# A change to a kernel

A Trainium2 kernel in raw Bass. Each change is traced through the code before it is run; then its result is given, and at the end why.

## The inputs

From the reference program:

~~~python
D_MODEL = 1024
BATCH = 1
SEQ = 1024
DEPTH = 1
GRID_W = 64
CTX_LEN = 256
D_MIX = D_MODEL
F_WIDTH = D_MIX // 4
N_FGROUPS = 4
FGROUP_DIM = F_WIDTH // N_FGROUPS
SSD_WIDTH = D_MIX - F_WIDTH
SSD_HEAD_DIM = 64
SSD_HEADS = SSD_WIDTH // SSD_HEAD_DIM
SSD_GROUPS = 4
HEADS_PER_GROUP = SSD_HEADS // SSD_GROUPS
D_STATE = 128
BC_WIDTH = SSD_GROUPS * D_STATE
CONV_DIM = SSD_WIDTH + 2 * BC_WIDTH
D_CONV = 7
CHUNK = 128
XBC_OFF = F_WIDTH + SSD_WIDTH
IN_WIDTH = XBC_OFF + CONV_DIM + 2 * SSD_HEADS
D_FF = -(-8 * D_MODEL // (3 * 256)) * 256
N_MOD = 6
EPS = 1e-6
DEPTH_2 = 2
N_MIXERS = 2
N_ATTN_LAYERS = (DEPTH_2 + 1) // 2
N_POOL_LAYERS = DEPTH_2 // 2
N_HEADS = 16
QK_NOPE_DIM = 64
QK_ROPE_DIM = 32
V_HEAD_DIM = 64
Q_LORA_RANK = 256
KV_LORA_RANK = 128
ROPE_THETA = 10000.0
Q_BLOCK = 128
POOL_WINDOWS = (2, 4, 8, 16)
N_POOL_GROUPS = 4
POOL_GROUP_DIM = D_MODEL // N_POOL_GROUPS
N_EXPERT_GROUPS = 8
EXPERTS_PER_GROUP = 8
TOP_K_IN_GROUP = 2
D_EXPERT = 256
LN_EPS = 1e-5
def setup_inputs(seed=0):
    out = dict(first_inputs(seed))
    for name, value in second_inputs(seed + 1).items():
        if name != "x":
            out[name + "_2"] = value
    return out
def setup_inputs(seed=0):
    import zlib
    import numpy as np
    out = dict(_drawn_inputs(seed))
    spreads = {}
    factors = {'ctx': 3.363,
     'b_ada': 2.746,
     'conv_b': 6.462,
     'd_skip': 7.714,
     'mla_q_norm_2': 8.0,
     'mla_kv_norm_2': 8.0,
     'pool_b_2': 3.255,
     'moe_b_grp_2': 21.82,
     'moe_b_exp_2': 24.087}
    for name, (base, spread) in spreads.items():
        noise = np.random.default_rng([zlib.crc32(name.encode()), seed]).standard_normal(out[name].shape)
        drawn = base * np.exp(spread * noise) if base else spread * noise
        out[name] = __import__('jax').numpy.asarray(drawn.astype(out[name].dtype))
    for name, factor in factors.items():
        out[name] = (out[name] * factor).astype(out[name].dtype)
    return out
~~~

## The kernel

This version passes the check below. Parts that the changes do not touch are left out, as marked.

~~~python
from contextlib import ExitStack
import numpy as np
import concourse.bass as bass
from concourse import mybir
F32 = mybir.dt.float32
F32R = mybir.dt.float32r
I32 = mybir.dt.int32
U32 = mybir.dt.uint32
BF16 = mybir.dt.bfloat16
ALU = mybir.AluOpType
ACT = mybir.ActivationFunctionType
AX = mybir.AxisListType
ds = bass.ds
P = 128
L = 1024
D = 1024
LC = 256
NT = L // P
NTC = LC // P
KD = D // P
# ... lines 21 to 45 left out
NE = 64
# ... lines 47 to 59 left out
C_ID, C_UP, C_LO, C_SUP, C_NEG, C_IOTA, C_TOK, C_CB, C_SB, C_FREQ = 0, 128, 256, 384, 512, 640, 768, 784, 912, 1040
# ... lines 61 to 68 left out
COL_GSSD, COL_QN, COL_KVN, COL_CB, COL_LN = 32, 38, 40, 41, 41 + NCV
# ... lines 70 to 120 left out
def keep_busy(pe, K, bank, count):
    for _ in range(count):
        pe.matmul(K.ps[bank][:, :], K.cst[:, C_ID:C_ID + P], K.cst[:, 0:512], start=True, stop=True)
def modulation(nc, K, A):
    NTT = NT + NTC
    with ExitStack() as ctx:
# ... lines 127 to 137 left out
        mm, ev, tr, ok = K.sem("ada_mm"), K.sem("ada_ev"), K.sem("ada_tr"), K.sem("ada_ok")
        ss, rs, junk = sb("ss", [P, NTT]), sb("rs", [P, NTT]), sb("junk", [P, D])
        x_in = [K.sem(f"ada_x{t}") for t in range(NTT)]
        sq, var, root, inv, scaled_a, scaled_v, turned, out_a, out_v, ab = (
            K.sem("ada_" + n) for n in ("sq", "var", "root", "inv", "scaleda", "scaledv", "turned", "outa", "outv", "ab"))
        ones_ok, copied = K.sem("ada_ones"), K.sem("ada_copied")
# ... lines 144 to 152 left out
        ident = K.cst[:, C_ID:C_ID + P]
# ... lines 154 to 289 left out
    K.wz = flat[:, 0:6 * L].rearrange("p (k n) -> p k n", k=KD)
    K.wu = flat[:, 6 * L:8 * L].rearrange("p (k n) -> p k n", k=KD)
    K.late = [flat[:, 10 * L:12 * L], flat[:, 12 * L:14 * L]]
    K.z_in, K.u_in, K.dt_in, K.g_in = (K.sem("pj_" + n) for n in ("z_in", "u_in", "dt_in", "g_in"))
# ... lines 294 to 300 left out
def projections(nc, K, A):
    w_dram = A["w_in"][0].rearrange("(k p) n -> p k n", p=P)
    XF, XFc, HT, HTc, ZT = K.XF, K.XFc, K.HT, K.HTc, K.ZT
    V = XF[:, 10:14, :].rearrange("p a b -> p (a b)").rearrange("p (t n) -> p t n", n=512)
    HH, HHc, HL, HLc = K.HH, K.HHc, K.HL, K.HLc
    ps = K.ps
# ... lines 307 to 309 left out
    with ExitStack() as ctx:
        def sb(n, s, d=F32):
            return ctx.enter_context(nc.sbuf_tensor("pj_" + n, s, d))
        with nc.sbuf_tensor("pj_zh1", [P, KD, 256], F32R) as under:
            zh1 = under
        wbuf = sb("w", [P, 2, KD, P])
        with nc.sbuf_tensor("pj_zh0", [P, KD, 512], F32R) as under:
            zh = [under, zh1]
        with nc.sbuf_tensor("pj_uh", [P, KD, 256], F32R) as under:
# ... lines 319 to 331 left out
        with nc.sbuf_tensor("pj_dT", [P, 3 * P], F32) as turned:
# ... lines 333 to 340 left out
        mm = [K.sem(f"pj_mm{s}") for s in range(2)]
# ... lines 342 to 354 left out
        ident = K.cst[:, C_ID:C_ID + P]
        GATES = [(K.G1, 0, 1, 0, 6), (K.G1, 1, 1, 1, 7), (K.G2, 0, 2, 2, 6), (K.G2, 1, 2, 3, 7)]
        with nc.Block() as block:
# ... lines 358 to 622 left out
            def _(dve):
# ... lines 624 to 644 left out
                turned = ps[6][:, 0:3 * P].rearrange("p (u j n) -> p j u n", u=3, j=4)
# ... lines 646 to 754 left out
def ssd(nc, K, A):
    XF, XFc, TOK, ps, cst = K.XF, K.XFc, K.TOK, K.ps, K.cst
    Y = XF[:, 0:6, :].rearrange("p a b -> p (a b)").rearrange("p (t n) -> p t n", n=SW)
    K.Y = Y
    ident = cst[:, C_ID:C_ID + P]
# ... lines 760 to 802 left out
        K.v_back, K.z_back = K.sem("sd_vback"), K.sem("sd_zback")
# ... lines 804 to 1005 left out
def mixer_output(nc, K, A):
    Y, ZT, V, HT, X, ps = K.Y, K.ZT, K.V, K.HT, K.X, K.ps
    ident = K.cst[:, C_ID:C_ID + P]
    wo = K.XF[:, 6:14, :]
    NJ = SW // P
    with ExitStack() as ctx:
# ... lines 1012 to 1027 left out
        (wo_in, four, gat, sq, sqd, rt, inv, nrm, tr, eva, evv, f_ev, mm, cpy, sq2, var2, rt2, fin, addd) = (K.sem("mo_" + n) for n in (
            "woin", "four", "gat", "sq", "sqd", "rt", "inv", "nrm", "tr", "eva", "evv", "fev", "mm", "cpy", "sq2", "var2", "rt2", "fin", "addd"))
        K.x_out = [K.sem(f"mo_xout{t}") for t in range(NT)]
        with nc.Block() as block:
# ... lines 1032 to 1093 left out
            def _(act):
# ... lines 1095 to 1125 left out
                for g in range(0, 2 * NJ, 2):
                    act.wait_ge(tr, g + 1)
                    act.activation(HT[:, 2 + g // 2, 0:512], ps[4 + g % 4][:, :], ACT.Identity,
                                   scale=K.cols[:, COL_GSSD + g // 2:COL_GSSD + g // 2 + 1], bias=0.0).then_inc(eva, 1)
# ... lines 1130 to 1220 left out
def gate_up(nc, K, A, xreg, xreg_r):
    ps, X = K.ps, K.X
    ident = K.cst[:, C_ID:C_ID + P]
    UNITS = 2 * NPAIR
    w_dram = [A[name][0].rearrange("(k p) n -> p k n", p=P) for name in ("w_gate", "w_up")]
    with ExitStack() as ctx:
        def sb(n, s, d=F32):
            return ctx.enter_context(nc.sbuf_tensor("gu_" + n, s, d))
        with nc.sbuf_tensor("gu_er", [P, 8, 512], F32R, align_bytes=LINE) as under:
            er = under
        early = ctx.enter_context(nc.sbuf_tensor("gu_e", [P, 8, 512], F32, align_bytes=LINE))
        full11, full21 = early[:, 0:4, :], early[:, 4:8, :]
        with nc.sbuf_tensor("gu_f", [P, 4, 4, 512], F32) as under:
# ... lines 1234 to 1257 left out
        K.gu_silud = silud
# ... lines 1259 to 1278 left out
        with nc.Block() as block:
# ... lines 1280 to 1348 left out
            def _(act):
                act.wait_ge(var, 1)
                act.activation(rs[:, :], ss[:, :], ACT.Sqrt).then_inc(root, 1)
                def evict(g):
                    k, h = tile_group(g)
                    act.wait_ge(tr, g + 1)
                    act.activation(hi[g // 4][:, k % 4, :], turned_bank(g), ACT.Identity, scale=K.A2[:, k:k + 1],
                                   bias=K.B2[:, k:k + 1]).then_inc(b_hi, 1)
# ... lines 1357 to 1405 left out
            def _(dve):
                dve.tensor_scalar(ss[:, :], ss[:, :], 1.0 / D, EPS, ALU.mult, ALU.add).then_inc(var, 1)
                dve.wait_ge(root, 1)
# ... lines 1409 to 1436 left out
                def combine(u, i):
                    m, out = u % 2, (gate, mid)[u % 2]
                    bank = [ps[4 * m + n] for n in range(4)]
                    counted = 5 * (u // 2)
                    if i == 1:
# ... lines 1442 to 1445 left out
                        dve.tensor_tensor(out[:, 0, :], first[:, :], bank[1][:, :], ALU.add).then_inc(post[m], 1)
                    elif i == 3:
                        dve.wait_ge(done, 7 * u + i + 1)
                        dve.wait_ge(post[m], counted + 1)
                        dve.tensor_tensor(first[:, :], first[:, :], bank[3][:, :], ALU.add).then_inc(post[m], 1)
                    elif i == 4:
# ... lines 1452 to 1455 left out
                        dve.tensor_tensor(out[:, 2, :], out[:, 2, :], bank[2][:, :], ALU.add).then_inc(post[m], 1)
                    elif i == 5:
# ... lines 1458 to 1461 left out
                        dve.tensor_tensor(out[:, 3, :], first[:, :], bank[0][:, :], ALU.add).then_inc(post[m], 1)
                    elif i == 6:
                        dve.wait_ge(done, 7 * u + i + 1)
                        dve.tensor_tensor(out[:, 1, :], first[:, :], bank[3][:, :], ALU.subtract).then_inc(post[m], 1)
# ... lines 1466 to 1498 left out
                dve.tensor_tensor(t1, full12, full11, ALU.subtract).then_inc(ts, 1)
                split(0, 2)
                dve.wait_ge(ts, 1)
                dve.tensor_tensor(t2, full22, t1, ALU.subtract).then_inc(ts, 1)
                dve.wait_ge(ts, 2)
# ... lines 1504 to 1507 left out
                dve.tensor_tensor(t3, t2, full11, ALU.subtract).then_inc(ts, 1)
                split(0, 4)
                dve.wait_ge(ts, 3)
                dve.wait_ge(tl, 2)
                dve.tensor_tensor(t4, t2, full21, ALU.subtract).then_inc(ts, 1)
# ... lines 1513 to 1548 left out
    K.dn_raw = [xreg[:, 6 * D + s * D:6 * D + (s + 1) * D].rearrange("p (a n) -> p a n", n=512) for s in (2, 3, 0, 1)]
    K.dn_in = [K.sem(f"dn_r{s}") for s in range(NRAW)]
# ... lines 1551 to 1561 left out
def down(nc, K, A, xreg):
    ps, X = K.ps, K.X
# ... lines 1564 to 1566 left out
    with ExitStack() as ctx:
# ... lines 1568 to 1571 left out
        K.dn_extra = extra = sb("extra", [P, NRAW, 512])
        t1, t2 = sb("t1", [P, NPAIR, 512]), sb("t2", [P, NPAIR, 512])
        xin = sb("xin", [P, NX, D])
        sq, root, eps = sb("sq", [P, 2, NT]), sb("root", [P, NT]), sb("eps", [P, 1])
# ... lines 1576 to 1581 left out
        formed, d_hi, d_lo, done, copied, post, ones, squared, total, rooted, gained, fin, mulled, mid_ok, mid_out = (
            K.sem("dn_" + n) for n in ("formed", "dhi", "dlo", "done", "copied", "post", "ones", "squared", "total", "rooted",
# ... lines 1584 to 1593 left out
        with nc.Block() as block:
            @block.sync
            def _(sp):
# ... lines 1597 to 1607 left out
                for n in range(LAST_PAIR, LAST):
                    load(n)
                    if n % NPAIR == 0 and n // NPAIR in range(1, 1 + NX):
                        t = n // NPAIR - 1
                        sp.dma_start(xin[:, t, :], K.xrow[t * P:(t + 1) * P, :]).then_inc(x_in[t], 16)
                for t in range(NX, NT):
                    sp.wait_ge(fin, t - NX + 1)
                    sp.dma_start(xin[:, t % NX, :], K.xrow[t * P:(t + 1) * P, :]).then_inc(x_in[t % NX], 16)
            @block.tensor
            def _(pe):
                for n, (x, p) in enumerate(STEPS):
                    op = ops[n % NSLOT]
                    pe.wait_ge(d_lo, n + 1)
                    for j in range(4):
                        if p == 0 and x in (P5, P3):
                            pe.wait_ge(copied, (j if x == P5 else 4 + j) + 1)
# ... lines 1624 to 1632 left out
            def _(act):
# ... lines 1634 to 1646 left out
                def copy(x, j):
# ... lines 1648 to 1650 left out
                    last.then_inc(copied, 1)
# ... lines 1652 to 1656 left out
                def square_root(t):
                    if t >= 4:
                        act.wait_ge(total, t - 3)
                    act.activation(root[:, t:t + 1], sq[:, 0, t:t + 1], ACT.Sqrt, scale=1.0 / D, bias=eps[:, 0:1]).then_inc(rooted, 1)
# ... lines 1661 to 1691 left out
            def _(dve):
# ... lines 1693 to 1711 left out
                def combine(x, j):
                    dve.wait_ge(done, NPAIR * (x + 1))
                    if x in (P2, P5):
                        dve.wait_ge(copied, (j if x == P2 else 4 + j) + 1)
# ... lines 1716 to 1721 left out
                def finish(t):
                    dve.wait_ge(rooted, t + 1)
                    dve.reciprocal(root[:, t:t + 1], root[:, t:t + 1])
                    dve.drain()
                    dve.wait_ge(gained, t + 1 if t < 4 else t + 5)
                    dve.wait_ge(x_in[t % NX], 16 * (t // NX + 1))
                    dve.scalar_tensor_tensor(out=X[:, t, :], in0=X[:, t, :], scalar=root[:, t:t + 1], in1=xin[:, t % NX, :],
                                             op0=ALU.mult, op1=ALU.add).then_inc(fin, 1)
# ... lines 1730 to 1751 left out
def first_block(nc, K, A, lasting):
    K.midrow = nc.dram_tensor("midrow", [P, 7, NPAIR, 512], F32).ap()
    with ExitStack() as ctx, ExitStack() as x_ctx, ExitStack() as h_ctx:
        def right(stack, n, s, d=F32, line=32):
            return stack.enter_context(nc.sbuf_tensor(n, s, d, side="right", align_bytes=line))
        K.x_ss = right(ctx, "x_ss", [P, NT])
        K.G1, K.G2 = right(ctx, "G1", [P, D], line=LINE), right(ctx, "G2", [P, D])
# ... lines 1759 to 1761 left out
        K.HH = [h.rearrange("p (k n) -> p k n", k=KD) for h in half]
        K.HHc = high[:, KD * 512:KD * 512 + KD * LC].rearrange("p (k n) -> p k n", k=KD)
        xreg = right(x_ctx, "x1", [P, 10 * D])
        K.XC = xreg[:, :].rearrange("p (t n) -> p t n", n=D)
        K.X = K.XC[:, 0:NT, :]
        K.ZT = xreg[:, 0:NT * SW].rearrange("p (t n) -> p t n", n=SW)
        K.V = xreg[:, NT * SW:NT * SW + NT * 512].rearrange("p (t n) -> p t n", n=512)
        with ExitStack() as under:
            low = right(under, "h1r", [P, 10 * D], F32R)
        K.HL = low[:, 0:KD * L].rearrange("p (k t) -> p k t", t=L)
        K.HLc = low[:, KD * L:KD * L + KD * LC].rearrange("p (k t) -> p k t", t=LC)
        hreg = right(h_ctx, "h1", [P, 10 * D])
        K.HT = hreg[:, 0:KD * L].rearrange("p (k t) -> p k t", t=L)
        K.HTc = hreg[:, KD * L:KD * L + KD * LC].rearrange("p (k t) -> p k t", t=LC)
        K.TOK = hreg[:, :].rearrange("p (t n) -> p t n", n=SW + 512)
        K.hraw = hreg[:, :]
        with ExitStack() as ssd_ctx:
            def sb2(n, s, d=F32):
                return ssd_ctx.enter_context(nc.sbuf_tensor(n, s, d))
            with nc.sbuf_tensor("XFr", [P, NCV, L], F32R, align_bytes=LINE) as under:
                K.XL = under[:, :, :].rearrange("p a b -> p (a b)")
            K.XF = ssd_ctx.enter_context(nc.sbuf_tensor("XF", [P, NCV, L], F32, align_bytes=LINE))
            with nc.sbuf_tensor("XFcr", [P, 10 * LC], F32R) as under:
# ... lines 1785 to 1799 left out
        K.X = lasting.enter_context(nc.sbuf_tensor("x2", [P, NT, D], F32, align_bytes=LINE))[:, :, :]
# ... lines 1801 to 1805 left out
        at, used[0] = used[0], used[0] + n
        return spare[:, at:at + n].rearrange("p (a n) -> p a n", n=shape[1])
    K.wq_hi, K.wq_lo = ([[None, None] for s in range(2)] for n in range(2))
    K.wk_hi, K.wk_lo = [None, None], [None, None]
# ... lines 1810 to 1814 left out
        K.wk_hi[s], K.wk_lo[s] = place(2, 64), place(2, 64)
    K.CKV_hi, K.CKV_lo = place(1, L)[:, 0, :], place(1, L)[:, 0, :]
    K.CQ_hi = place(2, L)
# ... lines 1818 to 1840 left out
        last = pool.tensor_tensor(lo, x[:, :, :], hi.bitcast(F32), ALU.subtract)
    return last
def latents(nc, K, A):
    X, HT, ps, cst = K.X, K.HT, K.ps, K.cst
    ident = cst[:, C_ID:C_ID + P]
# ... lines 1846 to 1848 left out
    with ExitStack() as ctx:
# ... lines 1850 to 1860 left out
        (w_in, p_in, pr, tr0, ev0, mm, ev, sq, var, rt, rc, nm, rope, sins, tr, eva, evv, vmm, ve, one) = (K.sem("la_" + n) for n in (
# ... lines 1862 to 1868 left out
        stored = K.sem("la_stored")
        with nc.Block() as block:
            @block.sync
            def _(sp):
# ... lines 1873 to 1876 left out
                sp.dma_start(K.xrow.rearrange("(t p) n -> p t n", p=P), X).then_inc(stored, 16)
                sp.wait_ge(stored, 16)
            @block.tensor
            def _(pe):
# ... lines 1881 to 1888 left out
                pe.transpose(ps[6][:, 0:NT], posr[:, :], ident[0:NT, 0:NT]).then_inc(pr, 1)
                pe.wait_ge(w_in, 32)
                for t in range(NT):
# ... lines 1892 to 1896 left out
                    last.then_inc(mm, 1)
                pe.wait_ge(rope, 1)
                for n in range(NS):
                    s, c = src[n // 2]
                    if n in (8, 10):
                        pe.wait_ge(nm, (n - 6) // 2)
# ... lines 1903 to 1916 left out
            def _(act):
                for n in range(2 * NT):
                    t, h = n // 2, n % 2
                    act.wait_ge(tr0, n + 1)
                    act.activation(HT[:, 4 * h:4 * h + 4, t * P:(t + 1) * P], ps[n % 4][:, :].rearrange("p (k q) -> p k q", q=P), ACT.Copy).then_inc(ev0, 1)
# ... lines 1922 to 1924 left out
                for t in range(NT):
                    act.wait_ge(mm, t + 1)
# ... lines 1927 to 1932 left out
                act.wait_ge(var, 1)
                act.activation(ss[:, :, :], ss[:, :, :], ACT.Sqrt).then_inc(rt, 1)
                for n in range(0, NS, 2):
# ... lines 1936 to 1939 left out
                    else:
                        act.activation(to[:, 0:512], ps[n % 4][:, :], ACT.Identity, scale=K.cols[:, col:col + 1], bias=0.0).then_inc(eva, 1)
# ... lines 1942 to 1945 left out
            def _(pool):
# ... lines 1947 to 1954 left out
                pool.wait_ge(mm, NT)
                split_query_weights(pool, K, 0)
            @block.vector
            def _(dve):
# ... lines 1959 to 2001 left out
                dve.tensor_scalar(ss[:, 1, :], ss[:, 1, :], 1.0 / KVL, EPS, ALU.mult, ALU.add).then_inc(var, 1)
# ... lines 2003 to 2013 left out
                dve.tensor_tensor(lat[:, :, QL:QL + KVL], lat[:, :, QL:QL + KVL], ss[:, 1, :].unsqueeze(2).to_broadcast([P, NT, KVL]), ALU.mult).then_inc(nm, 1)
                evict(0)
                dve.tensor_tensor(lat[:, :, 0:QL], lat[:, :, 0:QL], ss[:, 0, :].unsqueeze(2).to_broadcast([P, NT, QL]), ALU.mult).then_inc(nm, 1)
# ... lines 2017 to 2039 left out
def attention(nc, K, A):
    ps, cst = K.ps, K.cst
    ident = cst[:, C_ID:C_ID + P]
    OF = K.HT
    TURNS_ = attention_turns()
    at = {turn: n for n, turn in enumerate(TURNS_)}
    with ExitStack() as ctx:
# ... lines 2047 to 2061 left out
        def bank(n):
# ... lines 2063 to 2065 left out
        def turned(m):
            return m + high(m)
        last_of_group = {15: 0, 7: 1}
        with nc.Block() as block:
# ... lines 2070 to 2098 left out
            def _(pe):
# ... lines 2100 to 2109 left out
                def keys(n, p):
# ... lines 2111 to 2113 left out
                    for c in range(2):
                        cols = slice(c * 512, (c + 1) * 512)
                        for x, y, z in ((wk_hi, CKV_hi, 0), (wk_hi, CKV_lo, 1), (wk_lo, CKV_hi, 2)):
                            last = pe.matmul(bank(n)[:, cols], x[p % 2].rearrange("p w n -> p (w n)"), y[:, cols], start=z == 0, stop=z == 2)
                    last.then_inc(item, 1)
                def queries(n, p, w):
                    bank_free(n)
                    for c in range(2):
                        cols = slice(c * 512, (c + 1) * 512)
                        for k in range(2):
                            for x, y, z in ((wq_hi, CQ_hi, 0), (wq_hi, CQ_lo, 1), (wq_lo, CQ_hi, 2)):
                                last = pe.matmul(bank(n)[:, cols], x[p % 2][w][:, k, :], y[:, k, cols], start=k == 0 and z == 0, stop=k == 1 and z == 2)
                    last.then_inc(item, 1)
                def scores(n, p, i):
# ... lines 2128 to 2136 left out
                    q, key, S = QT[p % 2][w][:, t * P:(t + 1) * P], K.KT[p % 2][w], bank(n)
# ... lines 2138 to 2142 left out
                def turn(p, i):
# ... lines 2144 to 2146 left out
                    for b in range(0, t + 1, 4):
# ... lines 2148 to 2151 left out
                        for k in range(b, min(b + 4, t + 1)):
                            last = pe.transpose(ps[4 + b // 4][:, (k - b) * P:(k - b + 1) * P], PR[m % 3][:, k * P:(k + 1) * P], ident)
                        last.then_inc(tT, 1)
                def apply(p, i):
# ... lines 2156 to 2166 left out
                    for j in range(4):
                        last = pe.transpose(ps[7][:, j * P:(j + 1) * P], RB[:, j, :], ident)
                    last.then_inc(rt, 1)
                done, group = [], None
                for n, (kind, p, i) in enumerate(TURNS_):
# ... lines 2172 to 2175 left out
                    else:
                        scores(n, p, i)
                        if group is not None:
# ... lines 2179 to 2189 left out
            def _(act):
                def keys(n, p):
                    act.wait_ge(item, n + 1)
                    act.activation(K.KT[p % 2][0][0:64, :], bank(n)[0:64, :], ACT.Identity, bias=0.0)
                    act.activation(K.KT[p % 2][1][64:P, :], bank(n)[64:P, :], ACT.Identity, bias=0.0).then_inc(k_ev, 1)
# ... lines 2195 to 2198 left out
                def weights(n, p, i):
# ... lines 2200 to 2202 left out
                    if m >= 3:
                        act.wait_ge(tT, turned(m - 2))
                    e = (t + 1) * P
                    act.activation(PR[m % 3][:, 0:e], bank(n)[:, 0:e], ACT.Exp, bias=nmx[:, p % 2, i:i + 1], accum_out=sums[:, p % 2, t, w:w + 1])
                    act.drain()
                    act.sem_inc(ex, 1)
                def copy_turned(p, i):
# ... lines 2210 to 2213 left out
                    act.wait_ge(tT, turned(m + 1))
                    act.wait_ge(pv, 2 * p)
                    act.activation(PT[w][:, 4:t + 1, (t % 4) * P:(t % 4 + 1) * P], ps[5][:, 0:(t - 3) * P].rearrange("p (k q) -> p k q", q=P),
                                   ACT.Identity, bias=0.0).then_inc(ta, 1)
# ... lines 2218 to 2229 left out
            def _(dve):
                dve.tensor_copy(mask[:, 0, :], ident)
                dve.tensor_copy(mask[:, 1, :], cst[:, C_NEG:C_NEG + P]).then_inc(m_ok, 1)
                def queries(n, p, w):
                    dve.wait_ge(item, n + 1)
                    dve.tensor_tensor(QT[p % 2][w][:, :], bank(n), K.CS[w][:, :], ALU.mult).then_inc(q_ev, 1)
                def row_max(n, p, i):
                    g, t, w = PAIR_ITEMS[i]
                    dve.wait_ge(item, n + 1)
                    dve.tensor_reduce(nmx[:, p % 2, i:i + 1], bank(n)[:, 0:(t + 1) * P], AX.X, ALU.max, negate=True).then_inc(mx, 1)
                def copy_turned(p, i):
# ... lines 2241 to 2243 left out
                    dve.wait_ge(tT, turned(m + 1) - (1 if t >= 4 else 0))
# ... lines 2245 to 2258 left out
                for n, (kind, p, i) in enumerate(TURNS_):
                    if kind == "q":
                        queries(n, p, i)
                    elif kind == "s":
# ... lines 2263 to 2265 left out
                        if group is not None:
# ... lines 2267 to 2276 left out
def attention_output(nc, K, A, R):
    OF, X, ps, HT = K.HT, K.X, K.ps, K.VV
    ident = K.cst[:, C_ID:C_ID + P]
    NR = 8 + NE
    with ExitStack() as ctx:
        def sb(n, s, d=F32):
            return ctx.enter_context(nc.sbuf_tensor("ao_" + n, s, d))
        g, b = sb("g", [P, D]), sb("b", [P, D])
        wr = sb("wr", [P, KD, NR])
        OH = [sb(f"oh{i}", [P, KD, P], F32R)[:, :, :] for i in range(2)]
        OL = [K.OL, K.spare_rows]
        WH, WL = K.WO_hi, K.WO_lo
        o_hi, o_lo, w_hi, w_lo = (K.sem("ao_" + n) for n in ("ohi", "olo", "whi", "wlo"))
# ... lines 2290 to 2297 stand in the diff
                for t in range(NT):
                    sp.dma_start(X[:, t, :], K.xrow[t * P:(t + 1) * P, :]).then_inc(x_in[t], 16)
                    if t == 1:
                        sp.dma_start(g[:, :], A["ln_g_2"][0, 0:1, :].to_broadcast([P, D])).then_inc(gb_in, 16)
                        sp.dma_start(b[:, :], A["ln_b_2"][0, 0:1, :].to_broadcast([P, D])).then_inc(gb_in, 16)
                sp.dma_start(wr[:, :, 0:8], A["moe_w_grp_2"][0].rearrange("(k p) n -> p k n", p=P)).then_inc(wr_in, 16)
# ... lines 2304 to 2330 stand in the diff
                                         start=k == 0, stop=k == KD - 1)
                    last.then_inc(lg, 1)
                def products(t, h, k):
                    cols = slice(h * 512, (h + 1) * 512)
                    for o, w, z in ((OH, WH, 0), (OH, WL, 1), (OL, WH, 2)):
                        last = pe.matmul(ps[(2 * t + h) % 4][:, :], o[t % 2][:, k, :], w[:, k, cols],
                                         start=k == 0 and z == 0, stop=k == KD - 1 and z == 2)
                    if k == KD - 1:
                        last.then_inc(mm, 1)
                keep_busy(pe, K, 6, 2)
                for t in range(NT):
# ... lines 2342 to 2348 left out
                    for h in range(2):
                        n = 2 * t + h
                        if n >= 4:
                            pe.wait_ge(done, n - 3)
                        for k in range(KD):
                            if h == 1 and k == 2:
                                turn(t - 1)
                            products(t, h, k)
                        if t == 1 and h == 1:
# ... lines 2358 to 2363 stand in the diff
            def _(act):
                def copy_turned(t):
# ... lines 2366 to 2371 stand in the diff
                act.wait_ge(K.wo_in, 16)
                for k in range(KD):
                    act.activation(WH[:, k, :], K.WO[:, k, :], ACT.Copy).then_inc(w_hi, 1)
                split(1)
# ... lines 2376 to 2392 stand in the diff
                    dve.tensor_tensor(WL[:, k, :], K.WO[:, k, :], WH[:, k, :].bitcast(F32), ALU.subtract).then_inc(w_lo, 1)
                split(1)
                for t in range(NT):
                    dve.wait_ge(x_in[t], 16)
                    for h in range(2):
                        n = 2 * t + h
                        x = X[:, t, h * 512:(h + 1) * 512]
                        dve.wait_ge(mm, n + 1)
# ... lines 2401 to 2430 stand in the diff
            return ctx.enter_context(nc.sbuf_tensor("mla_" + n, s, d))
        with nc.sbuf_tensor("mla_WOh", [P, KD, D], F32R, align_bytes=LINE) as under, nc.sbuf_tensor("mla_OL", [P, KD, P], F32R) as slot:
            K.WO_hi, K.OL = under, slot[:, :, :]
        with nc.sbuf_tensor("mla_CQl", [P, 2, L], F32R, align_bytes=LINE) as under:
            K.CQ_lo = under
        K.CQ = ctx.enter_context(nc.sbuf_tensor("mla_CQ", [P, 2, L], F32, align_bytes=LINE))
        K.CKV = sb("CKV", [P, L])
        K.KT = [[sb(f"KT{s}{w}", [P, L]) for w in range(2)] for s in range(2)]
        K.CS = [sb(f"CS{w}", [P, L]) for w in range(2)]
        K.VV = sb("VV", [P, NT, D])
        K.wo_in = K.sem("mla_wo_in", lasting=True)
        pairs = ExitStack()
        K.wq = [[pairs.enter_context(nc.sbuf_tensor(f"mla_wq{s}{w}", [P, 2, P], F32, side="right")) for w in range(2)] for s in range(2)]
        K.wk = [pairs.enter_context(nc.sbuf_tensor(f"mla_wk{s}", [P, 2, 64], F32, side="right")) for s in range(2)]
        with nc.sbuf_tensor("mla_WOq", [P, KD * D], F32R) as under:
            split_places(K, under)
        with nc.sbuf_tensor("mla_WKV", [P, AH, P], F32) as K.WKV:
            latents(nc, K, A)
        with nc.sbuf_tensor("mla_WOl", [P, KD, D], F32R) as under:
            K.WO_lo = under
        K.WO = sb("WO", [P, KD, D])
# ... lines 2452 to 2458 stand in the diff
    sp.dma_start(K.WE[slot], src).then_inc(sem, 16)
FIRST_KNOWN = GRANULES * TURNS.index(0)
KNOWN = (FIRST_KNOWN, FIRST_KNOWN + 1)
LAST = GRANULES * len(TURNS) - 1
AHEAD = 5
def piece_places():
    held, home, follows = [-1] * len(SEATS), {}, {}
# ... lines 2466 to 2478 left out
    return (K.known_in[KNOWN.index(n)], 64) if n in KNOWN else (K.g_in[n % AHEAD], landed(n))
# ... lines 2480 to 2494 left out
def routing_buffers(nc, K, tag, banks, calls):
    R = Memory()
    R.calls, R.ctx = calls, ExitStack()
    R.place = {t: (bank, t - a) for bank, (a, b) in zip(banks, calls) for t in range(a, b)}
    NR = 8 + NE
    def sb(n, s, d=F32):
        return R.ctx.enter_context(nc.sbuf_tensor(tag + n, s, d, side="right"))
    R.br = sb("br", [P, NR])
    R.LG = sb("LG", [P, NT, NR])
    R.g8, R.e8 = sb("g8", [P, NT, 8]), sb("e8", [P, NT, 8])
    R.gi, R.ei = sb("gi", [P, NT, 8], U32), sb("ei", [P, NT, 8], U32)
    R.gs, R.oh, R.xe, R.es = sb("gs", [P, NT]), sb("oh", [P, NT, 8]), sb("xe", [P, NT, 8]), sb("es", [P, NT, 8])
    R.pick = sb("pick", [P, 4, NE])
    R.ek, R.r_ = sb("ek", [P, 2, NT]), sb("r", [P, 2, NT])
    R.Ak = [sb(f"A{k}", [P, NT, NE]) for k in range(2)]
    R.AS = sb("AS", [P, NT, NE], BF16)
    R.sub, R.a_ok, R.br_in = (K.sem(tag + n, lasting=True) for n in ("sub", "a_ok", "br_in"))
    return R
# ... lines 2513 to 2525 stand in the diff
    dve.drain()
    for t in range(a, b):
        dve.max_index(R.gi[:, t, :], R.g8[:, t, :], R.LG[:, t, 0:8])
    dve.tensor_tensor(R.xe[:, ts, :], R.LG[:, ts, 0:8], R.g8[:, ts, 0:1].to_broadcast([P, n, 8]), ALU.subtract).then_inc(R.sub, 1)
    dve.drain()
    dve.tensor_copy(R.gs[:, ts], R.gi[:, ts, 0])
    dve.drain()
    dve.tensor_tensor(R.oh[:, ts, :], iota(8), R.gs[:, ts].unsqueeze(2).to_broadcast([P, n, 8]), ALU.is_equal)
    dve.drain()
    dve.tensor_tensor(R.pick[:, 0:n, :].rearrange("p t (g j) -> p t g j", g=8), R.LG[:, ts, 8:NR].rearrange("p t (g j) -> p t g j", g=8),
                      R.oh[:, ts, :].unsqueeze(3).to_broadcast([P, n, 8, 8]), ALU.mult)
    dve.drain()
    dve.tensor_reduce(R.es[:, ts, :], R.pick[:, 0:n, :].rearrange("p t (g j) -> p t j g", g=8), AX.X, ALU.add)
    dve.drain()
    for t in range(a, b):
        dve.max(R.e8[:, t, :], R.es[:, t, :])
    dve.drain()
    for t in range(a, b):
        dve.max_index(R.ei[:, t, :], R.e8[:, t, :], R.es[:, t, :])
    dve.tensor_tensor(R.r_[:, 0, ts], R.e8[:, ts, 1], R.e8[:, ts, 0], ALU.subtract).then_inc(R.sub, 1)
    dve.drain()
    dve.tensor_copy(R.ek[:, :, ts], R.ei[:, ts, 0:2].rearrange("p t k -> p k t"))
    dve.drain()
    for k in range(2):
        dve.scalar_tensor_tensor(out=R.ek[:, k, ts], in0=R.gs[:, ts], scalar=8.0, in1=R.ek[:, k, ts], op0=ALU.mult, op1=ALU.add)
    dve.drain()
    for k in range(2):
        dve.tensor_tensor(R.Ak[k][:, ts, :], iota(NE), R.ek[:, k, ts].unsqueeze(2).to_broadcast([P, n, NE]), ALU.is_equal)
    dve.drain()
    dve.tensor_tensor(R.AS[:, ts, :], R.Ak[0][:, ts, :], R.Ak[1][:, ts, :], ALU.add).then_inc(R.a_ok, 1)
def gather_rows(pool, K, q, place, sem):
    pool.indirect_dma_start(place, None, K.xrow, bass.IndirectOffsetOnAxis(ap=K.GIDX[:, q:q + 1], axis=0),
                            bounds_check=L - 1, oob_is_err=False).then_inc(sem, 16)
def routing(nc, K, A, layer, tag, R):
    ps, cst = K.ps, K.cst
    xe, r_, Ak, AS = R.xe, R.r_, R.Ak, R.AS
    F, ovc = K.F, K.ovc
    with ExitStack() as ctx:
# ... lines 2564 to 2571 left out
        one, before, code, numbers = (sb(n, [P, P], BF16) for n in ("one", "before", "code", "numbers"))
# ... lines 2573 to 2580 left out
        with nc.Block() as block:
# ... lines 2582 to 2596 left out
            def _(pe):
# ... lines 2598 to 2614 left out
                pe.matmul(ps[2][:, :].rearrange("p (t e) -> p t e", e=NE), code[:, :],
                          ranked_at[:, :].unsqueeze(1).to_broadcast([P, NT, NE]), start=False, stop=True).then_inc(cmm, 1)
# ... lines 2617 to 2627 left out
            def _(act):
# ... lines 2629 to 2631 left out
                for xg in gather_buffers(K):
                    act.activation(xg.rearrange("p (k n) -> p k n", n=P), cst[:, C_ID:C_ID + P].unsqueeze(1).to_broadcast([P, KD, P]),
                                   ACT.Copy, scale=0.0)
            @block.vector
            def _(dve):
# ... lines 2637 to 2687 left out
                dve.tensor_tensor(BO[:, :, :], iota(MAIN).unsqueeze(1).to_broadcast([P, 2 * NT, MAIN]),
                                  blf[:, :].unsqueeze(2).to_broadcast([P, 2 * NT, MAIN]), ALU.is_equal)
                dve.tensor_tensor(K.GT[:, 1, :], K.GT[:, 0, :], r_[:, 0, :], ALU.mult)
                dve.drain()
                for v in range(2):
                    last = dve.tensor_tensor(BV[:, :, v, :], BO[:, :, :],
                                             cst[:, C_VAL:C_VAL + 4 * NT].rearrange("p (n v) -> p n v", v=2)[:, :, v].unsqueeze(2).to_broadcast([P, 2 * NT, MAIN]), ALU.mult)
# ... lines 2695 to 2711 left out
    ps, cst, F = K.ps, K.cst, K.F
# ... lines 2713 to 2718 left out
        base, at, ge, rwf, blf = (sb(n, [P, 2 * NT]) for n in ("base", "at", "ge", "rwf", "blf"))
# ... lines 2720 to 2796 left out
def ranked_experts(nc, K, A, layer, tag, ctx, E):
    ps, cst = K.ps, K.cst
    ident = cst[:, C_ID:C_ID + P]
    hr, place = K.hreg, K.place
    NW, NG, NY = len(TURNS), 4, 3
# ... lines 2802 to 2804 left out
    turned = [sum((n + 1) // 2 for n in passes[:x]) for x in range(NW)]
# ... lines 2806 to 2823 left out
    E.turned, E.multiplied, E.before_last, E.scattered = tx, ym, end[NW - 2], [(sc[i], 16 * len(range(i, MAIN, NY))) for i in range(NY)]
# ... lines 2825 to 2868 left out
    def tensor(pe):
        def turn_x(x):
            for q in range(start[x], end[x]):
                pe.wait_ge(ga[q % NG], 16 * (q // NG + 1))
                for h, copied in enumerate((txa, txv)):
                    if q >= 1:
                        pe.wait_ge(copied, q)
# ... lines 2876 to 2913 left out
        def last_second_product():
# ... lines 2915 to 2917 left out
            for kk in range(2):
                pe.wait_ge(K.last_in[kk], 64)
                for q in range(start[x], end[x]):
                    i = q - start[x]
                    if kk == 0:
                        pe.wait_ge(thv, turned[x] + i // 2 + 1)
# ... lines 2924 to 2932 left out
        def second_product(x):
            n = x * GRANULES + 2
            pe.wait_ge(*arrival(K, n))
            for q in range(start[x], end[x]):
                i = q - start[x]
                pe.wait_ge(thv, turned[x] + i // 2 + 1)
# ... lines 2939 to 2981 left out
    def vector(dve):
# ... lines 2983 to 2992 left out
        def copy_h(x):
            for m in range((passes[x] + 1) // 2):
                n = min(2, passes[x] - 2 * m) * DE
                dve.wait_ge(th, turned[x] + m + 1)
# ... lines 2997 to 3014 left out
def experts(nc, K, A, layer, tag, first, count, w_in, w_base):
    ps, cst = K.ps, K.cst
    ident = cst[:, C_ID:C_ID + P]
# ... lines 3018 to 3033 left out
        def wait(eng, sem, b, n, least=0):
# ... lines 3035 to 3199 left out
def moe(nc, K, A, layer, R, after):
    with ExitStack() as ctx:
# ... lines 3202 to 3205 left out
        K.place = ring_places(K)
        K.g_in, K.known_in = [K.sem(f"moe{layer}_g{s}") for s in range(AHEAD)], K.known[layer]
        K.last_in = [K.sem(f"moe{layer}_last{k}") for k in range(2)]
        chosen = ExitStack()
        K.F = chosen.enter_context(nc.sbuf_tensor(f"moe{layer}_F", [P, 5, 2 * NT], F32))
        K.ovc = chosen.enter_context(nc.sbuf_tensor(f"moe{layer}_ovc", [NE, 1], F32))
# ... lines 3212 to 3214 left out
        K.WE = [w.rearrange("p (g n) -> p g n", n=PIECE) for w in raw]
        K.W13 = [w[:, 0:KD * 2 * DE].rearrange("p (k j n) -> p k j n", k=KD, j=2) for w in raw]
        K.W2 = [w[:, KD * 2 * DE:].rearrange("p (k n) -> p k n", k=2) for w in raw]
# ... lines 3218 to 3222 left out
        with ExitStack() as under:
            for i in range(AT_TOP):
                K.place.append(under.enter_context(nc.sbuf_tensor(f"moe{layer}_top{i}", [P, PIECE], F32, side="right"))[:, :])
# ... lines 3226 to 3251 left out
def between_experts(nc, K, A, R, ctx, E):
    ps = K.ps
    ident = K.cst[:, C_ID:C_ID + P]
    NR = 8 + NE
    X, hr, NX, NN = K.X, K.hreg, 7, 3
# ... lines 3257 to 3269 left out
    wr = early[:, 6 * D + 4 * (2 * P + 16):6 * D + 4 * (2 * P + 16) + KD * NR].rearrange("p (k n) -> p k n", k=KD)
# ... lines 3271 to 3275 left out
    (mix_in, band_in, row_in, gb_in, wr_in, ready, ones, gated, summed, root1, scale1, norm1, scaled, pooled, pm_ok, mixed,
     added, root2, scale2, norm2, out, turned, copied, lg, stored) = (K.sem("be_" + n) for n in (
        "mix_in", "band_in", "row_in", "gb_in", "wr_in", "ready", "ones", "gated", "summed", "root1", "scale1", "norm1", "scaled",
        "pooled", "pm_ok", "mixed", "added", "root2", "scale2", "norm2", "out", "turned", "copied", "lg", "stored"))
    def sync(sp):
        src = K.yrow.rearrange("(t p c) n -> t p c n", p=P, c=2)
        def load_x(t):
            sp.dma_start(X[:, t, :], K.xrow[t * P:(t + 1) * P, :]).then_inc(x_in[t], 16)
# ... lines 3284 to 3300 left out
        for t in range(1, NT):
# ... lines 3302 to 3305 left out
            if t == 2:
                sp.dma_start(g2, A["ln_g_2"][1, 0:1, :].to_broadcast([P, D])).then_inc(gb_in, 16)
                sp.dma_start(b2, A["ln_b_2"][1, 0:1, :].to_broadcast([P, D])).then_inc(gb_in, 16)
                sp.dma_start(wr[:, :, 0:8], A["moe_w_grp_2"][1].rearrange("(k p) n -> p k n", p=P)).then_inc(wr_in, 16)
                sp.dma_start(wr[:, :, 8:NR], A["moe_w_exp_2"][1].rearrange("(k p) n -> p k n", p=P)).then_inc(wr_in, 16)
                routing_bias(sp, A, R, 1)
        for t in range(NT):
            sp.wait_ge(out, t + 1)
            sp.dma_start(K.xrow[t * P:(t + 1) * P, :], X[:, t, :]).then_inc(stored, 16)
# ... lines 3315 to 3321 left out
        sp.wait_ge(R.br_in, 32)
        sp.wait_ge(stored, 16 * NT)
    def gpsimd(pool):
        pool.memset(eps[:, :], LN_EPS).then_inc(ones, 1)
    def vector(dve):
# ... lines 3327 to 3373 left out
        def gain_and_bias(t):
            dve.wait_ge(norm2, t + 1)
            if t == 0:
                dve.wait_ge(gb_in, 32)
# ... lines 3378 to 3396 left out
        dve.wait_ge(R.br_in, 32)
        for first, last in R.calls:
            dve.wait_ge(lg, last)
            choose_experts(dve, K, R, first, last)
    def scalar(act):
        def gate(t):
            act.wait_ge(y_in[t % NX], 16 * (t // NX + 1))
            act.activation(y[t % NX][:, 0, :], y[t % NX][:, 0, :], ACT.Identity, scale=K.GT[:, 0, t:t + 1], bias=0.0).then_inc(gated, 1)
# ... lines 3405 to 3457 left out
    def tensor(pe):
# ... lines 3459 to 3493 left out
        def logits(t):
# ... lines 3495 to 3497 left out
            bank, at = R.place[t]
# ... lines 3499 to 3513 left out
def final_norm(nc, K, A, ctx, E):
    X, ps = K.X, K.ps
# ... lines 3516 to 3525 left out
    ident = K.cst[:, C_ID:C_ID + P]
# ... lines 3527 to 3530 left out
    gb_in, ones, gated, summed, root, scale, normed, out, stored, formed, added, taken, grown = (K.sem("fn_" + n) for n in (
        "gb_in", "ones", "gated", "summed", "root", "scale", "normed", "out", "stored", "formed", "added", "taken", "grown"))
    def bank(t):
# ... lines 3534 to 3653 left out
        act.activation(factor_on, ident, ACT.Copy, scale=ALPHA).then_inc(formed, 1)
# ... lines 3655 to 3682 left out
def second_block(nc, K, A, lasting):
    K.yrow = nc.dram_tensor("yrow", [2 * L, D], F32).ap()
    K.clear()
    with nc.sbuf_tensor("hregr", [P, 9 * D], F32R, align_bytes=LINE) as under:
        K.spare_rows = under[:, 8 * D:].rearrange("p (k q) -> p k q", q=P)
    K.hreg = lasting.enter_context(nc.sbuf_tensor("hreg", [P, 9 * D], F32, align_bytes=LINE))[:, :]
    K.HT = K.hreg[:, 0:KD * L].rearrange("p (k t) -> p k t", t=L)
    with ExitStack() as ctx:
        def sb(n, s, d=F32):
            return ctx.enter_context(nc.sbuf_tensor(n, s, d))
        K.GT = sb("GT", [P, 2, NT])
        K.EO, K.ORD = sb("EO", [1, OVER + 1], I32), sb("ORD", [1, NE], I32)
        K.SIDX, K.GIDX = sb("SIDX", [P, NB], I32), sb("GIDX", [P, NB], I32)
        with nc.sbuf_tensor("moe_ring", [P, IN_RING, PIECE], F32, align_bytes=LINE) as under:
            K.weights = under
        K.place = ring_places(K)
        K.known = [[K.sem(f"moe{layer}_known{g}", lasting=True) for g in range(len(KNOWN))] for layer in range(2)]
# ... lines 3700 to 3712 left out
    def sem(name, lasting=False):
        s = nc.alloc_semaphore(name=name)
        if not lasting:
            held.append(s)
        return s
# ... lines 3718 to 3722 left out
def build(nc, A):
    with ExitStack() as ctx:
# ... lines 3725 to 3733 left out
        K.xrow = nc.dram_tensor("xrow", [L, D], F32).ap()
# ... lines 3735 to 3764 left out
~~~

## The check

Each version is built for the chip and then run in the instruction-level simulator with its race detector on. The run must end, and the outputs must be finite and agree with the reference within bounds. A version can fail by a data race, a semaphore race, a deadlock, NaN or inf, wrong values, a read of memory that it has not written, or a refusal by the build. The simulator fills memory that was never written with NaN and refuses most reads of bytes that still belong to an earlier tile. The race detector takes semaphore waits and drains, with what follows from them, as order. Queue order serves between TensorE's matmuls and transposes, except in the row-tile case below; on another engine it does not order a compute instruction's write after an earlier compute instruction's read, whatever the distance. It also counts as data races, when nothing orders them, two engines on one PSUM bank and 32-partition quadrant, reads included; two matmuls from different row tiles of one tiling mode into one bank and quadrant; and two Pool instructions in which different Q7 cores both read or both write the same 16 partitions, the cores being counted from each operand's start partition. A wait on an engine's compute instruction covers its earlier compute instructions. Most reads of SBUF or PSUM bytes last written under another tensor's name are refused, padding included.

## Change 1, to the kernel above

~~~diff
--- before.py
+++ after.py
@@ -2290,8 +2290,8 @@
         stats, mv = sb("stats", [P, NT, 2, 6]), sb("mv", [P, NT, 2])
         sd, nm = sb("sd", [P, NT]), sb("nm", [P, NT])
         x_in = [K.sem(f"ao_x{t}") for t in range(NT)]
-        (mm, done, gb_in, wr_in, var, root, rstd, normed, bd, turned, copied, lg, stored) = (K.sem("ao_" + n) for n in (
-            "mm", "done", "gb_in", "wr_in", "var", "root", "rstd", "normed", "bd", "turned", "copied", "lg", "stored"))
+        (mm, done, gb_in, wr_in, var, root, centred, bd, turned, copied, lg, stored, b_turned, b_copied, b_mm, b_added) = (K.sem("ao_" + n) for n in (
+            "mm", "done", "gb_in", "wr_in", "var", "root", "centred", "bd", "turned", "copied", "lg", "stored", "bturned", "bcopied", "bmm", "badded"))
         with nc.Block() as block:
             @block.sync
             def _(sp):
@@ -2304,27 +2304,42 @@
                 sp.dma_start(wr[:, :, 8:NR], A["moe_w_exp_2"][0].rearrange("(k p) n -> p k n", p=P)).then_inc(wr_in, 16)
                 routing_bias(sp, A, R, 0)
                 for t in range(NT):
-                    sp.wait_ge(bd, t + 1)
-                    sp.dma_start(K.xrow[t * P:(t + 1) * P, :], X[:, t, :]).then_inc(stored, 16)
                     if t == NT - 2:
                         sp.wait_ge(mm, 2 * NT)
                         load_known(sp, K, A, 0, 0, 3)
+                    sp.wait_ge(bd, t + 1)
+                    sp.dma_start(K.xrow[t * P:(t + 1) * P, :], X[:, t, :]).then_inc(stored, 16)
                 load_known(sp, K, A, 0, 3, 7)
                 sp.wait_ge(stored, 16 * NT)
             @block.tensor
             def _(pe):
                 def turn(t):
-                    pe.wait_ge(bd, t + 1)
+                    pe.wait_ge(centred, t + 1)
                     if t >= 1:
                         pe.wait_ge(copied, 2 * t)
+                        pe.wait_ge(b_copied, 2)
                     for h in range(2):
                         for k in range(4):
                             last = pe.transpose(ps[4 + h][:, k * P:(k + 1) * P], X[:, t, (4 * h + k) * P:(4 * h + k + 1) * P], ident)
                         last.then_inc(turned, 1)
+                def turn_bias():
+                    pe.wait_ge(gb_in, 32)
+                    pe.wait_ge(copied, 2)
+                    for h in range(2):
+                        for k in range(4):
+                            last = pe.transpose(ps[4 + h][:, k * P:(k + 1) * P], b[:, (4 * h + k) * P:(4 * h + k + 1) * P], ident)
+                        last.then_inc(b_turned, 1)
+                def bias_logits():
+                    pe.wait_ge(b_copied, 2)
+                    for k in range(KD):
+                        last = pe.matmul(ps[7][:, 0:NR], HT[:, k, (NT - 1) * P:], wr[:, k, :], start=k == 0, stop=k == KD - 1)
+                    last.then_inc(b_mm, 1)
                 def logits(t):
                     pe.wait_ge(copied, 2 * t + 2)
-                    if t == NT - 1:
-                        pe.wait_ge(done, 2 * t - 1)
+                    if t == NT - 2:
+                        pe.wait_ge(done, 2 * t + 1)
+                    if t == 4:
+                        pe.wait_ge(b_added, 1)
                     bank, at = R.place[t]
                     for k in range(KD):
                         last = pe.matmul(ps[bank][:, at * NR:(at + 1) * NR], HT[:, k, t * P:(t + 1) * P], wr[:, k, :],
@@ -2358,6 +2373,12 @@
                             pe.wait_ge(wr_in, 32)
                         if h == 1:
                             logits(t - 1)
+                        if t == 1 and h == 1:
+                            turn_bias()
+                        if t == 2 and h == 1:
+                            bias_logits()
+                pe.wait_ge(done, 2 * NT - 2)
+                keep_busy(pe, K, 1, 1)
                 turn(NT - 1)
                 logits(NT - 1)
             @block.scalar
@@ -2366,6 +2387,10 @@
                     for h in range(2):
                         act.wait_ge(turned, 2 * t + h + 1)
                         act.activation(HT[:, 4 * h:4 * h + 4, t * P:(t + 1) * P], ps[4 + h][:, :].rearrange("p (k q) -> p k q", q=P), ACT.Copy).then_inc(copied, 1)
+                def copy_bias():
+                    for h in range(2):
+                        act.wait_ge(b_turned, h + 1)
+                        act.activation(HT[:, 4 * h:4 * h + 4, (NT - 1) * P:], ps[4 + h][:, :].rearrange("p (k q) -> p k q", q=P), ACT.Copy).then_inc(b_copied, 1)
                 def split(t):
                     act.activation(OH[t % 2], OF[:, :, t * P:(t + 1) * P], ACT.Copy).then_inc(o_hi, 1)
                 split(0)
@@ -2376,17 +2401,21 @@
                 for t in range(NT):
                     act.wait_ge(var, t + 1)
                     act.activation(sd[:, t:t + 1], mv[:, t, 1:2], ACT.Sqrt).then_inc(root, 1)
-                    act.wait_ge(rstd, t + 1)
-                    act.activation(X[:, t, :], X[:, t, :], ACT.Identity, scale=sd[:, t:t + 1], bias=nm[:, t:t + 1]).then_inc(normed, 1)
                     if t + 2 < NT:
                         act.wait_ge(mm, 2 * t + 2)
                         split(t + 2)
                     copy_turned(t)
+                    if t == 0:
+                        copy_bias()
             @block.vector
             def _(dve):
                 def split(t):
                     dve.wait_ge(o_hi, t + 1)
                     dve.tensor_tensor(OL[t % 2], OF[:, :, t * P:(t + 1) * P], OH[t % 2].bitcast(F32), ALU.subtract).then_inc(o_lo, 1)
+                def finish(t):
+                    dve.wait_ge(turned, 2 * t + 2)
+                    dve.scalar_tensor_tensor(out=X[:, t, :], in0=X[:, t, :], scalar=sd[:, t:t + 1], in1=b[:, :],
+                                             op0=ALU.mult, op1=ALU.add).then_inc(bd, 1)
                 split(0)
                 for k in range(KD):
                     dve.wait_ge(w_hi, k + 1)
@@ -2401,30 +2430,36 @@
                         dve.scalar_tensor_tensor(out=x, in0=x, scalar=ALPHA, in1=ps[n % 4][:, :], op0=ALU.mult, op1=ALU.add).then_inc(done, 1)
                         dve.drain()
                         dve.bn_stats(stats[:, t, h, :], x)
+                        if h == 0 and 1 <= t < NT - 1:
+                            finish(t - 1)
                     dve.drain()
                     dve.bn_aggr(mv[:, t, :], stats[:, t, :, :].rearrange("p h c -> p (h c)"))
                     dve.drain()
                     dve.tensor_single_scalar(mv[:, t, 1:2], mv[:, t, 1:2], LN_EPS, ALU.add).then_inc(var, 1)
+                    dve.tensor_single_scalar(nm[:, t:t + 1], mv[:, t, 0:1], -1.0, ALU.mult)
+                    dve.drain()
+                    if t == 0:
+                        dve.wait_ge(gb_in, 32)
+                    dve.scalar_tensor_tensor(out=X[:, t, :], in0=X[:, t, :], scalar=nm[:, t:t + 1], in1=g[:, :], op0=ALU.add, op1=ALU.mult).then_inc(centred, 1)
                     dve.wait_ge(root, t + 1)
                     dve.reciprocal(sd[:, t:t + 1], sd[:, t:t + 1])
-                    dve.drain()
-                    dve.scalar_tensor_tensor(out=nm[:, t:t + 1], in0=mv[:, t, 0:1], scalar=-1.0, in1=sd[:, t:t + 1], op0=ALU.mult, op1=ALU.mult).then_inc(rstd, 1)
-                    dve.wait_ge(normed, t + 1)
-                    if t == 0:
-                        dve.wait_ge(gb_in, 32)
-                    dve.tensor_tensor(X[:, t, :], X[:, t, :], g[:, :], ALU.mult)
-                    dve.drain()
-                    dve.tensor_tensor(X[:, t, :], X[:, t, :], b[:, :], ALU.add).then_inc(bd, 1)
                     if t + 2 < NT:
                         split(t + 2)
+                    if t == 3:
+                        dve.wait_ge(R.br_in, 32)
+                        dve.wait_ge(b_mm, 1)
+                        dve.tensor_tensor(R.br[:, :], ps[7][:, 0:NR], R.br[:, :], ALU.add).then_inc(b_added, 1)
                     if t == NT - 3:
-                        dve.wait_ge(R.br_in, 32)
                         dve.wait_ge(lg, 4)
-                        choose_experts(dve, K, R, 0, 4)
-                dve.wait_ge(lg, NT - 1)
-                choose_experts(dve, K, R, 4, NT - 1)
+                        choose_experts(dve, K, R, 0, 4, sd)
+                    if t == NT - 2:
+                        dve.wait_ge(lg, 6)
+                        choose_experts(dve, K, R, 4, 6, sd)
+                finish(NT - 2)
+                dve.drain()
+                finish(NT - 1)
                 dve.wait_ge(lg, NT)
-                choose_experts(dve, K, R, NT - 1, NT)
+                choose_experts(dve, K, R, 6, NT, sd)
 def mla(nc, K, A):
     with ExitStack() as ctx:
         def sb(n, s, d=F32):
@@ -2452,7 +2487,7 @@
         attention(nc, K, A)
         pairs.close()
         K.clear()
-        K.routing = R = routing_buffers(nc, K, "ro0_", (6, 7, 0), ((0, 4), (4, NT - 1), (NT - 1, NT)))
+        K.routing = R = routing_buffers(nc, K, "ro0_", (6, 7, 0), ((0, 4), (4, NT - 2), (NT - 2, NT)))
         attention_output(nc, K, A, R)
 def expert_weights(sp, K, A, layer, e, slot, sem):
     src = A["moe_w"][layer][ds(e, 1)].rearrange("e g p n -> p (e g) n")
@@ -2513,13 +2548,18 @@
 def routing_bias(sp, A, R, layer):
     sp.dma_start(R.br[:, 0:8], A["moe_b_grp_2"][layer:layer + 1, :].to_broadcast([P, 8])).then_inc(R.br_in, 16)
     sp.dma_start(R.br[:, 8:8 + NE], A["moe_b_exp_2"][layer:layer + 1, :].to_broadcast([P, NE])).then_inc(R.br_in, 16)
-def choose_experts(dve, K, R, a, b):
+def choose_experts(dve, K, R, a, b, scale=None):
     cst, NR, n, ts = K.cst, 8 + NE, b - a, slice(a, b)
     def iota(w):
         return cst[:, C_IOTA:C_IOTA + w].unsqueeze(1).to_broadcast([P, n, w])
     bank, at = R.place[a]
-    dve.tensor_tensor(R.LG[:, ts, :], K.ps[bank][:, at * NR:(at + n) * NR].rearrange("p (t n) -> p t n", n=NR),
-                      R.br[:, :].unsqueeze(1).to_broadcast([P, n, NR]), ALU.add)
+    if scale is None:
+        dve.tensor_tensor(R.LG[:, ts, :], K.ps[bank][:, at * NR:(at + n) * NR].rearrange("p (t n) -> p t n", n=NR),
+                          R.br[:, :].unsqueeze(1).to_broadcast([P, n, NR]), ALU.add)
+    else:
+        for t in range(a, b):
+            dve.scalar_tensor_tensor(out=R.LG[:, t, :], in0=K.ps[bank][:, (at + t - a) * NR:(at + t - a + 1) * NR], scalar=scale[:, t:t + 1],
+                                     in1=R.br[:, :], op0=ALU.mult, op1=ALU.add)
     dve.drain()
     for t in range(a, b):
         dve.max(R.g8[:, t, :], R.LG[:, t, 0:8])
~~~

### Trace

1. The hunks, in the diff's order.
 - Semaphores: `rstd` and `normed` go; `centred`, `b_turned`, `b_copied`, `b_mm`, `b_added` come. No new SBUF tensor.
 - `sp`: at t=6 the `mm` wait and `load_known(…, 0, 3)` move ahead of the wait on `bd` 7.
 - `pe` helpers: `turn` waits `centred` and `b_copied`; `turn_bias` (banks 4, 5) and `bias_logits` (bank 7, HT columns 896:1024) are new; `logits` gates t=6 on `done` and t=4 on `b_added`.
 - `pe` loop: bias calls at t=1 and t=2; a filler matmul into bank 1.
 - `act`: normalising activation removed; `copy_bias` after `copy_turned(0)`.
 - `dve`: X becomes (x − mean)·g, then `finish` gives X·sd + b; `R.br` is augmented from bank 7; the calls become (0,4), (4,6), (6,8).
 - `routing_buffers`: bank 7 holds t=4,5; bank 0 holds t=6,7.
 - `choose_experts`: optional `scale`.

2. Arithmetic. `sd` holds sqrt(var+eps), then its reciprocal r. Old X was (x−mean)·r·g+b. New X is ((x+nm)·g)·r+b with nm=−mean, the same. Logits are r·[((x−mean)g)·wr] + (b·wr + bias), also the same. Each partition of `b` holds the whole vector, so a transposed block has b[feature] in every column, and `lhsT.T @ wr` gives b·wr in all 128 rows. The shapes agree: lhsT [128,128], wr [128,72], output `ps[7][:, 0:72]`, one bank.

3. First trips, `pe` against `dve`. At t=1, h=1, k=2, `turn(0)` needs `centred` 1. The DVE reaches that after `mm` 1 and 2 and `gb_in` 32. Does `finish(0)` inside DVE t=1, h=0 block the PE? It waits `turned` 2, which `turn(0)` gives after product n=2. The PE needs no `done` for n=3 (the wait begins at n=4), so it arrives. `logits(0)` waits `copied` 2. ACT at t=0 has waited `var` 1 and `mm` 2, split tile 2, then copies on `turned` 1 and 2. No cycle.

4. Bias turn. After `logits(0)`, `turn_bias` waits `gb_in` 32 and `copied` 2, so banks 4 and 5 have been read by ACT. `b_turned` 1, 2 feed `copy_bias`, next in ACT's order, giving `b_copied` 2. `turn(1)` waits `copied` 2 and `b_copied` 2 before overwriting those banks. ACT depends on nothing later, so both order and progress hold.

5. HT columns 896:1024 are borrowed. Writer: `copy_bias`. Reader: `bias_logits`, after `b_copied` 2; `wr_in` 32 was waited at t=1. The next writer is `copy_turned(7)`, which waits `turned` 15 and 16. Those transposes follow the bias matmuls on the PE, and the Trainium skill (TensorE page) states that matmuls complete in program order. The overwrite is ordered after the read.

6. Bank 7. The bias matmuls write it at PE t=2. DVE t=3 waits `b_mm` 1 and `R.br_in` 32, reads bank 7 and increments `b_added`. `logits(4)`, run at PE t=5, waits `b_added` 1. Can the DVE stall the PE here? At DVE t=3 the add needs `b_mm`, issued at the end of PE t=2 after `logits(1)` with `copied` 4. That is met by `turn(1)` and ACT t=1. Closed. The add has one PSUM and one SBUF input, which is legal for VectorE.

7. Bank 0 for t=6 and 7. Products use bank (2t+h)%4, so bank 0 sees n=0, 4, 8, 12 and nothing later. `logits(6)` runs at PE t=7 after n=15 and waits `done` 13, which counts n=12. `logits(7)` starts with start=True in columns 72:144; by the PSUM page this clears bits, not data, and the t=6 group is finished, so its values stay. The DVE reads bank 0 only after `lg` 8.

8. The filler at bank 1: its last product is n=13, evicted at `done` 14. The line is `pe.wait_ge(done, 2 * NT - 2)` = 14. Nothing reads bank 1 after it in this function.

9. Middle and last trips. DVE t=5 waits `lg` 4, given by `logits(3)` at PE t=4. DVE t=6 waits `lg` 6, from `logits(5)` at the end of PE t=6. That PE stretch needs `done` 9 and 10 for n=12, 13, `centred` 6 and `copied` 12. ACT t=5 waits `mm` 12 before split(7), and all of those are earlier. At t=7, n=14 and 15 need `done` 11 and 12, and `turn(6)` needs `centred` 7 and `copied` 12. `logits(6)` needs `done` 13 and `copied` 14. `turn(7)` needs `centred` 8. `finish(6)` waits `turned` 14 and `finish(7)` waits 16. All are reachable.

10. Same-engine hazards on the DVE, since DRAIN timing alone is no fence by the VectorE page. `bn_stats` reads X before the centring write: an explicit `dve.drain()` lies between. `nm` is written, then drained, then read as a scalar. `reciprocal` writes sd[t]; `finish(t)` runs in trip t+1 after the drain behind `done`. For t=6 several drains of trip 7 intervene. For t=7 the drain between the two `finish` calls serves. `finish` also rereads centred X; the same drains cover it.

11. Cross-engine hazards on X. The transposes read X[:,t,:] after `centred` t+1, and `finish(t)` writes it after `turned` 2t+2, both halves. ACT no longer touches X. The store waits `bd` t+1; `bd` rises in order 0..5 within trips 1..6, then 6 and 7, so the counts match the rows. ACT writes sd[t] before `root` t+1, and the reciprocal waits for it. With `rstd` and `normed` gone, no wait on either remains in the printed lines.

12. `choose_experts` with `scale`: one PSUM input, one SBUF input, a [P,1] scalar. sd[0:4] at t=5, sd[4:6] at t=6 and sd[6:8] at the end were all drained after their reciprocals. `R.br` was augmented at t=3, with drains before t=5. `R.pick[:, 0:n]` has n ≤ 4, and its reuse follows drains. Three calls still give three `a_ok` and six `sub`. The `between_experts` call passes no scale and keeps the old form. The waits in `routing` are left out.

13. Is the earlier `load_known(0, 3)` a race? It used to follow `bd` 7 and `mm` 16; now it follows only `mm` 16. `mm` 16 covers the PE reads of OH, OL, WH and WL and, through `o_lo` and `w_lo`, the reads of OF and WO. A buffer used by all trips (g, b, sd, HT) would already have been hit by the old load, which preceded DVE completion of t=7. Only something dead by `bd` 7 but not by `mm` 16 could break, and none is printed.

14. Is `load_known(3, 7)` a race with `sd`, now read after `bd` 8? The destination map is left out. On the printed sizes W13+W2 is 6144 floats; three granules give 8 KiB pieces. Seven pieces is what the two dead 32 KiB regions, WO_hi and WO, hold between them if the ring starts at WO_hi: four in the first, three whole ones in the second. HT, live in both versions, is avoided the same way. No printed line puts a piece on `sd`.

15. Weighing. No fault was found. The riskiest new access is the shared use of bank 7 and HT's last block, closed by `pe.wait_ge(b_added, 1)` at t=4 and by the `turned` waits of `copy_turned(7)`. What remains is the unseen piece map against the longer life of `sd`, plus rounding that could flip a close expert choice. The forecast is that the version passes.

Verdict before the run: it passes the check (chance of passing: 87 in 100).

### Result

The version passed the check.

## Why change 1 passed

A near version failed with a data race:

~~~text
RaceCondition: Single-core race (core 0)
READ(ao_sd) without proper synchronization with prior op WRITE(ao_sd) which is DVE instruction #1744, but this READ is only synchronized with DVE instructions through #1743.
Prior Instruction I-16037 : DVE Reciprocal wait:S[ao_root]>=8 out=[dt.float32@ao_sd_set+7:[[8, 128], [1, 1]]] in=[dt.float32@ao_sd_set+7:[[8, 128], [1, 1]]] 
[cut]
~~~

From that version to this one:

~~~diff
--- before.py
+++ after.py
@@ -2457,4 +2457,5 @@
                         choose_experts(dve, K, R, 4, 6, sd)
                 finish(NT - 2)
+                dve.drain()
                 finish(NT - 1)
                 dve.wait_ge(lg, NT)
~~~

The easiest place to break is the last tile. `dve.reciprocal(sd[:, t:t + 1], sd[:, t:t + 1])` rewrites `sd` in place, and `finish(t)` reads it as `scalar=sd[:, t:t + 1]`. Tiles 0 to 5 are finished one trip later and tile 6 after trip 7, so drains intervene. Tile 7 has no later trip; only the `dve.drain()` between `finish(NT - 2)` and `finish(NT - 1)` separates the pair.

The near version differs by that line alone. Its message names the reciprocal waiting on `ao_root` >= 8 and writing `ao_sd_set+7`, instruction #1744, with the read ordered only through #1743. #1743 is likely the centring instruction that increments `centred`. `finish(7)` waits for `turned` 16, and `turn(7)` starts on `centred` 8, so that chain covers the centring write but not the reciprocal issued after it. The message cuts off the reader; `finish(7)` is the likely one.

The deciding rule is the check's: waits and drains count as order. The VectorE page agrees that a same-engine read after write is not safe by the automatic DRAIN; it says one intervening DVE op also removed the stale read it measured. `finish(6)` is such an op, yet the detector does not count it.

Bank 7 is closed by `b_mm` and `b_added`, bank 0 by `done` 13, and the borrowed block of `HT` by PE program order.

The trace in hindsight. The forecast was right. Step 10 decided it: it names "the drain between the two `finish` calls" as what serves tile 7, and the near version fails without exactly that line. Step 11 holds too: `turned` orders the store into X after the transposes, and by itself says nothing about `sd`.



Steps 13 and 14 rested on the left-out piece map and on a guessed ring layout. The pass settles for the simulator that the earlier `load_known(sp, K, A, 0, 0, 3)` and the longer life of `sd` cause no reported race, and that rounding changes stay within bounds. The waits in `routing` that step 12 left unseen are settled in the same way. None of this was run on a chip.

To carry over. When a per-tile finish is deferred to the next loop trip and relies on that trip's drains, check the tile finished after the loop: its cross-engine wait may cover only an instruction issued before the in-place reciprocal.
